# A change to a kernel

A Trainium2 kernel in raw Bass. Each change is traced through the code before it is run; then its result is given, and at the end why.

## The inputs

From the reference program:

~~~python
D_MODEL = 1024
BATCH = 1
SEQ = 256
DEPTH = 2
N_MIXERS = 2
SSM_EXPAND = 2
SSM_D_INNER = SSM_EXPAND * D_MODEL
SSM_HEADDIM = 64
SSM_N_HEADS = SSM_D_INNER // SSM_HEADDIM
SSM_N_GROUPS = 8
SSM_HEADS_PER_GROUP = SSM_N_HEADS // SSM_N_GROUPS
SSM_D_STATE = 128
SSM_CONV_K = 4
SSM_CHUNK = 128
SSM_CONV_DIM = SSM_D_INNER + 2 * SSM_N_GROUPS * SSM_D_STATE
SSM_IN_DIM = SSM_D_INNER + SSM_CONV_DIM + SSM_N_HEADS
ATTN_HEAD_DIM = 64
ATTN_N_HEADS = D_MODEL // (2 * ATTN_HEAD_DIM)
ATTN_V_DIM = 2 * ATTN_HEAD_DIM
ATTN_QKV_DIM = 3 * D_MODEL
ROT_DIM = ATTN_HEAD_DIM // 4
ROPE_THETA = 500000.0
Q_BLOCK = 128
MOE_GROUPS = 4
MOE_EXPERTS_PER_GROUP = 8
MOE_N_EXPERTS = MOE_GROUPS * MOE_EXPERTS_PER_GROUP
MOE_TOP_K = 2
MOE_D_FF = 512
MOE_BLOCK = 128
DEEPNORM_ALPHA = (2 * DEPTH) ** 0.25
DEEPNORM_BETA = (8 * DEPTH) ** -0.25
NORM_EPS = 1e-5
N_SSM_LAYERS = (DEPTH + N_MIXERS - 1) // N_MIXERS
N_ATTN_LAYERS = DEPTH // N_MIXERS
N_META = 16
EXPAND = 2
BLOCK = 128
def setup_inputs(seed=0):
    out = dict(first_inputs(seed))
    for name, value in second_inputs(seed + 1).items():
        if name != "x":
            out[name + "_2"] = value
    return out
def setup_inputs(seed=0):
    import zlib
    import numpy as np
    out = dict(_drawn_inputs(seed))
    spreads = {}
    factors = {'ssm_d': 5.437,
     'ssm_norm_w': 3.256,
     'attn_lam_k2': 3.53,
     'attn_subln_w': 5.825,
     'norm_g_2': 6.636,
     'mla_g_q_lat_2': 8.0,
     'mla_g_kv_lat_2': 8.0,
     'mla_g_qn_2': 8.0,
     'mla_g_kn_2': 8.0,
     'swa_g_qn_2': 8.0,
     'swa_g_kn_2': 8.0,
     'swa_sink_2': 8.0,
     'lru_b_a_2': 64.0,
     'lru_b_x_2': 63.924,
     'lru_conv_b_2': 8.0}
    for name, (base, spread) in spreads.items():
        noise = np.random.default_rng([zlib.crc32(name.encode()), seed]).standard_normal(out[name].shape)
        drawn = base * np.exp(spread * noise) if base else spread * noise
        out[name] = jnp.asarray(drawn.astype(out[name].dtype))
    for name, factor in factors.items():
        out[name] = (out[name] * factor).astype(out[name].dtype)
    return out
~~~

## The kernel

This version passes the check below. Parts that the changes do not touch are left out, as marked.

~~~python
import itertools
import math
from contextlib import ExitStack
import numpy as np
import concourse.bass as bass
from concourse import mybir
ALU = mybir.AluOpType
ACT = mybir.ActivationFunctionType
AXX = mybir.AxisListType.X
F32 = mybir.dt.float32
BF16 = mybir.dt.bfloat16
I32 = mybir.dt.int32
# ... lines 13 to 39 left out
    def __init__(self, sem, keys, after=None):
        self.sem, self.keys, self.raised, self.after = sem, list(keys), 0, after
# ... lines 42 to 46 left out
    def up(self, *key):
        assert self.keys[self.raised] == key, (self.keys[self.raised], key)
        assert not self.after or self.after.raised == len(self.after.keys)
        self.raised += 1
        return self.sem, 1
# ... lines 52 to 56 left out
    def up(self):
        self.n += 1
        return self.sem, 1
# ... lines 60 to 65 left out
        before, self.gone[id(b)], self.at[key] = self.gone.get(id(b)), gone, b
# ... lines 67 to 81 left out
def bc(ap, axis, n):
    a = ap.unsqueeze(axis)
    s = list(a.shape)
    s[axis] = n
    return a.broadcast_to(s)
def area(t, at, shape):
    n = int(np.prod(shape))
    ap = t[:, at:at + n]
    if len(shape) == 2:
        ap = ap.rearrange("p (a b) -> p a b", a=shape[0])
    elif len(shape) == 3:
        ap = ap.rearrange("p (a b c) -> p a b c", a=shape[0], b=shape[1])
    elif len(shape) == 4:
        ap = ap.rearrange("p (a b c d) -> p a b c d", a=shape[0], b=shape[1], c=shape[2])
    return ap
class Arena:
    def __init__(self, t, size, at=0):
        self.t, self.size, self.at = t, size, at
    def __call__(self, *shape):
        n = int(np.prod(shape))
        assert self.at + n <= self.size, (self.at, n, self.size)
        a = area(self.t, self.at, shape)
        self.at += n
        return a
def build(nc, A, out):
    ctx = ExitStack()
    with ctx:
# ... lines 109 to 114 left out
        def then(before, *ranges):
            return Sig(before.sem, each(*ranges), before)
# ... lines 117 to 137 left out
        big = sb("big", [128, 16 * 272])
        work = sb("work", [128, 7680])
# ... lines 140 to 161 left out
        vs, as_, gs = Steps(sem("dve_step")), Steps(sem("act_step")), Steps(sem("pool_step"))
# ... lines 163 to 167 left out
        ln_out = Sig(sem("ln_out"), [k + (i,) for k in NORMS for i in range(2)])
# ... lines 169 to 182 left out
        mm_y, mm_off, yv_in, off_in = sig("mm_y", G8), sig("mm_off", G8), sig("yv_in", G8), sig("off_in", G8)
# ... lines 184 to 192 left out
        silu_in, hs_in = sig("silu_in", L2, P16), sig("hs_in", L2, P16)
        gate_mm, up_mm = sig("gate_mm", L2, P16, range(2)), sig("up_mm", L2, P16, range(2))
        th_mm, hT_in, dn_mm = sig("th_mm", L2, P16), sig("hT_in", L2, P16), sig("dn_mm", L2, P16, range(2))
        ys0, ys1, spr_mm = sig("ys0", L2, P16), sig("ys1", L2, P16), sig("spr_mm", L2, P16[:-1])
        last_mm = Sig(sem("last_mm"), [(l, n, t) for l, t, n in each(L2, range(2), range(2))])
        x_pe, x_dve, x_act, x_dma = sem("x_pe"), sem("x_dve"), sem("x_act"), sem("x_dma")
        x_arrived, x_go_pe, x_go_act, x_go_sp = sem("x_arrived"), sem("x_go_pe"), sem("x_go_act"), sem("x_go_sp")
        ang_in, trig = sig("ang_in", range(2)), sig("trig", range(2))
        lp_in, lam_mm, lam_e = (sig(n, range(1)) for n in ("lp_in", "lam_mm", "lam_e"))
        QKV = [(0, w, t) for t in range(2) for w in range(3)] + [(1, 2, 0)] + [
            (1, w, t) for w in range(2) for t in range(2)] + [(1, 2, 1)]
        QKV_LOADS = [(0, 0), (0, 1), (0, 2), (1, 2), (1, 0), (1, 1)]
        qkv_mm, qkv_in = Sig(sem("qkv_mm"), QKV), Sig(sem("qkv_in"), QKV)
        roped = sig("roped", range(2), range(2))
        TQK = [(0, 0), (0, 1), (1, 0), (1, 1)]
        qkT_mm = Sig(sem("qkT_mm"), [k + (i,) for k in TQK for i in range(2)])
        qkT_in = Sig(sem("qkT_in"), qkT_mm.keys)
        sc_mm, sc_max, sc_exp = sig("sc_mm", H8, range(2)), sig("sc_max", H8), sig("sc_exp", H8, range(2))
        p_in, pT_mm, pT_in, av_mm, av_in = (sig(n, H8) for n in ("p_in", "pT_mm", "pT_in", "av_mm", "av_in"))
        sl_var, sl_rs, sl_in = sig("sl_var", range(2)), sig("sl_rs", range(2)), sig("sl_in", range(2))
        oT_mm, oT_in = sig("oT_mm", range(2), range(2)), sig("oT_in", range(2), range(2))
        ao_mm = sig("ao_mm", range(2), range(2), range(2))
        spl_abs, spl_ln = then(dt_abs, range(1)), then(dt_ln, range(1))
        ZR = [(0, 2), (0, 0), (0, 1), (1, 2), (1, 0), (1, 1)]
        z_sq, z_var, z_rs = Sig(y_sq.sem, ZR, y_sq), Sig(y_var.sem, ZR, y_var), Sig(sem("z_rs"), ZR)
        mz_in, mzT_in = then(ygT_in, range(1)), then(cs_in, range(1))
        mx_in = then(mzT_in, range(1))
        z_in = Sig(y_norm.sem, ZR[1:], y_norm)
# ... lines 221 to 227 stand in the diff
        LT = [(0, 0), (0, 1), (0, 2), (1, 0), (1, 1)]
        lT_mm, lT_in = Sig(sem("lT_mm"), LT), Sig(sem("lT_in"), LT)
        rz_mm, rz_in = then(mm_S, range(2)), then(sc_max, range(2))
        eg_mm, eg_in = then(rz_mm, range(16)), then(expa_e, range(16))
        PQ = [(u, t) for u in U8 for t in range(2 if 0 < u < 4 else 3)]
        pq_mm, pk_mm = Sig(mm_y.sem, PQ, mm_y), Sig(mm_off.sem, [k for k in PQ if k[0] < 5], mm_off)
        pq_in = Sig(sem("pq_in"), [(u, t) for u in U8 for t in range(2 if u else 3)])
        pk_in = Sig(sem("pk_in"), [k for k in pq_in.keys if k[0] < 5])
        pq_m, pk_m, kp_u = then(dte_d, range(4, 8)), then(e_sub, (4,)), sig("kp_u", range(4))
        NR = [(0, 0), (1, 0)] + [x for u in range(1, 8) for x in ([(0, u), (1, u)] if u <= 4 else [(0, u)])]
        nr_sq, nr_var, nr_rs, nr_in = (Sig(sem(n), NR) for n in ("nr_sq", "nr_var", "nr_rs", "nr_in"))
        TU = [(i, u, j) for i, u in NR for j in range(3 if u < 4 else 2)]
        tu_mm, tu_in = Sig(sem("tu_mm"), TU), Sig(sem("tu_in"), TU)
        es_mm = Sig(mm_seg.sem, [(u, j, t) for u in U8 for j in range(2) for t in range(2 if j else 3)], mm_seg)
        es_exp = then(nega_e, U8, range(2), range(3))
        es_max, sk_exp, ep_in = sig("es_max", U8, range(2)), sig("sk_exp", range(4, 8), range(2)), sig("ep_in", U8, range(2))
        tp_mm = sig("tp_mm", U8, range(2), range(3))
        tp_a = Sig(sem("tp_a"), [(u, j, k) for u in U8 for j in range(2) for k in ((0, 1, 2) if u < 4 else (0, 2))])
        tp_v = Sig(sem("tp_v"), [(u, j, 1) for u in range(4, 8) for j in range(2)])
        ev_mm, ev_in, mv_in = sig("ev_mm", U8, range(2)), sig("ev_in", U8, range(2)), then(acT_in, range(1, 4))
        EO = [(0, 0, t, i) for t in range(2) for i in range(2)] + [(0, 8, 0, 0), (0, 8, 1, 0), (0, 0, 2, 0)] + [
            (0, 8, 0, 1), (0, 8, 1, 1), (0, 8, 2, 0)] + [
            (1, k, t, 0) for k in (0, 8) for t in ((2, 0, 1) if k else range(3))]
        eo_mm = Sig(sem("eo_mm"), EO)
        eo_in = Sig(sem("eo_in"), [(0, 0), (0, 1), (0, 2), (1, 2), (1, 0), (1, 1)])
        oc_mm, og_mm, lr_mm = then(mm_conv, G8, range(2)), then(mm_z, G8, range(2)), then(tr_x, G8, G8)
        OUT = ((0, 0, 0, 512), (0, 1, 0, 512), (1, 0, 0, 512), (1, 1, 0, 256), (1, 1, 256, 256))
        oo_mm = Sig(mm_cb.sem, [(k, n, t, c) for k in (0, 8) for n, t, c, _ in OUT], mm_cb)
        oc_in, sq_in, b_in, y_in = then(conv, G8, range(2)), then(xd_in, G8), then(dec_d, G8), then(dec_in, G8)
        oo_in = Sig(yv_in.sem, [x[0:3] for x in OUT], yv_in)
        og_in, lr_in, lt_in = then(zs_in, G8, range(2)), then(mx_in, G8, G8), then(Bl_in, G8)
        la_in, rt_in, ix_in = then(dec_e, G8), then(S0_in, G8), then(y_rs, G8)
# ... lines 260 to 282 left out
        AHEAD = [[("qkv", 0, 0), ("qkv", 0, 1), ("qkv", 0, 2), ("qkv", 1, 2), ("qkv", 1, 0)],
                 [("lat", 0), ("lat", 1), ("eg", 0), ("uq", 0), ("ukv",)]]
# ... lines 285 to 308 left out
        ring.add(("lat", 0), 1, lat_mm(1, 0), E)
        ring.add(("lat", 1), 1, lat_mm(1, 1), E)
# ... lines 311 to 333 left out
        ygT = area(big, 0, (16, 256))
# ... lines 335 to 338 left out
        m = Arena(work, 7680)
# ... lines 340 to 349 left out
        gm, mx, mi, fi, s4 = m(2, 4), m(2, 8), m(2, 8), m(2, 8), m(2, 8)
        mxg, fe = m(2, 8), m(2, 8)
        wres, wtmp = m(2, 32), m(2, 32)
        m = Arena(work, 7680)
        S, SW, SWT = m(2, 2, 128), m(2, 2, 128), m(2, 2, 128)
        Sb = m(512).bitcast(BF16).rearrange("p (i t n) -> p i t n", i=2, t=2)
        xgT, sg, hs, hT = m(2, 8, 256), m(512), m(512), m(4, 128)
        rest = xgT[:, 1].rearrange("p k n -> p (k n)").rearrange("p (t n) -> p t n", t=2)
        ys, hb = area(big, 0, (1024,)), big[:, 1024:4096].bitcast(BF16).rearrange("p (i t n) -> p i t n", i=3, t=2)
        mst = small[:, 696:700]
        gx, hx, hTx = area(big, 2048, (512,)), area(big, 2560, (512,)), area(big, 3072, (4, 128))
        m = Arena(small, 704)
        cosT, sinT, ang, a2 = m(2, 8), m(2, 8), m(2, 8), m(2, 8)
        pf, lp, lam = m(2), m(2), m(4)
        mxs, sums, ss = [m(2, 2), m(2, 2)], [m(2, 2), m(2, 2)], m(4, 2)
        u4 = [m(2, 64) for _ in range(4)]
        m = Arena(work, 7680)
        qs, ks_, vs_ = m(2, 512), m(2, 512), [m(2, 512), m(2, 512)]
        ae = [m(2, 384), m(2, 384)]
        aT, osb = [m(3, 128), m(3, 128)], m(4, 2, 128)
        oT = area(big, 0, (8, 256))
        qT = [area(big, 2048, (4, 256)), area(big, 3072, (4, 256))]
        kT = [area(ring_t[:, NSLOT - 1, :], i * 1024, (4, 256)) for i in range(2)]
        m = Arena(small, 704)
        m(32)
        zss, zrs = m(3, 2), m(4)
        s2 = [m(3, 2), m(3, 2)]
        mxn, sm, esk = [m(3), m(3)], [m(3), m(3)], m(3)
        spl, sp2, sp3 = m(32), m(32), m(32)
# ... lines 379 to 385 stand in the diff
        lat, junk = area(work, m.at, (3, 704)), area(work, m.at + 2112, (384,))
        sqb_q, uq = m(3, 2, 192), m(3, 2, 64)
        es, pt = [m(3, 272), m(3, 272)], [m(3, 272), m(3, 272)]
        RQ, RK = m(3, 2, 64), m(3, 2, 64)
        tail = ring_t[:, NSLOT - 2:NSLOT, :].rearrange("p s n -> p (s n)")
        m = Arena(tail, 8192)
        UQ, UK = m(3, 2, 192), m(3, 2, 192)
        vb = [m(3, 2, 128), m(3, 2, 128)]
        QN, KN = [m(2, 272), m(2, 272)], [m(2, 272), m(2, 272)]
        QR, KR = [m(272), m(272)], [m(272), m(272)]
        QM, KM, VM = m(3, 4, 16), m(3, 4, 16), m(2, 128)
        yT = area(big, 0, (16, 272))
        rt = lnb[:, :, :].rearrange("p a b -> p (a b)")
        squares = [sqb_q, area(rt, 576, (3, 2, 192))]
        cM, sM = area(rt, 0, (3, 32)), area(rt, 96, (3, 32))
        cS, sS = area(rt, 192, (3, 64)), area(rt, 384, (3, 64))
        m = Arena(work, 7680)
        xc, sgt = [m(2, 272), m(2, 272)], [m(2, 272), m(2, 272)]
        rr, tu, hf = [m(2, 2, 272), m(2, 2, 272)], m(2, 2, 272), m(2, 2, 272)
        m = Arena(tail, 8192)
        ii, aa, tt = ([m(2, 2, 272), m(2, 2, 272)] for _ in range(3))
        def flat(x):
            return x.rearrange("p a b c -> p (a b c)")
        gate_b, up_b, th_b, row_b = ps[0], ps[1], ps[1], ps[2:4]
        def swt_b(p):
            return ps[0] if p else ps[1]
        macc = [[ps[4], ps[5]], [ps[6], ps[7]]]
        oacc = [[ps[2], ps[3]], [ps[7], ps[5]]]
        ab, eb, ob = Banks(ps), Banks(ps), Banks(ps)
# ... lines 415 to 422 left out
        def tensor_in(e, g, part):
# ... lines 424 to 426 left out
            half, j = part // 2, part % 2
# ... lines 428 to 447 left out
        def tensor_scan(e, g, part):
            i = g % 2
            BT, CT = cs[:, i, 2, :], cs[:, i, 3, :]
            if part == 0:
# ... lines 452 to 465 left out
            elif part == 1:
# ... lines 467 to 477 left out
                if g:
                    e.wait_ge(*off_in(g - 1))
                e.matmul(ps[6][:, 0:256], Bl, xde, start=True, stop=True).then_inc(*mm_S.up(g))
            elif part == 2:
# ... lines 482 to 510 left out
        def tensor_router(e, l, bank, turn, idle):
# ... lines 512 to 514 left out
            for t in range(2):
# ... lines 516 to 522 left out
                if l == 0 and t == 0:
                    e.wait_ge(*mz_in(0))
# ... lines 525 to 646 left out
        X_PE = [(t, what) for t in range(2) for what in ("u", "T", "d0", "d1")]
# ... lines 648 to 670 left out
        def tensor_crowded(e, l, i, x):
# ... lines 672 to 674 left out
            for t in range(2):
# ... lines 676 to 681 left out
                last.then_inc(*xp.up(t, "T"))
# ... lines 683 to 693 left out
        def vector_crowded(e, l, i, x):
            xp, xd, xa = Sig(x_pe, X_PE), Sig(x_dve, X_DVE), Sig(x_act, X_ACT)
            for t in range(2):
# ... lines 697 to 701 left out
                e.wait_ge(*xp(t, "T"))
# ... lines 703 to 861 left out
        def meta_proj(e, b, lhs, rhs, ks, cols, start=True, stop=True):
            ks = list(ks)
            for k in ks:
                j = k % 4
                i = e.matmul(b[32 * j:32 * j + 16, 0:cols], lhs(k), rhs(k), start=start and k < ks[0] + 4,
# ... lines 867 to 897 left out
        def tensor_scale_rows(e, t):
            b, gone = eb.take(("rz", t), rz_in(t))
            if gone:
                e.wait_ge(*gone)
            e.wait_ge(*z_in(0, t))
            e.matmul(b[:, 0:128], ones[:, :], zdiag[t], start=True, stop=True).then_inc(*rz_mm.up(t))
        def tensor_latent(e, s):
            a0, n, dT = ((0, 384, cqT), (384, 256, ckT))[s]
            e.wait_ge(*l_in(1))
            for j in range(n // 128):
# ... lines 908 to 910 left out
                e.transpose(b[:, 256:272], lat[0:16, 2, a0 + j * 128:a0 + (j + 1) * 128], ident[0:16, 0:16])
            for j in range(n // 128):
                for t in range(2):
                    last = e.transpose(eb["lT", s, j][:, t * 128:(t + 1) * 128],
                                       lat[:, t, a0 + j * 128:a0 + (j + 1) * 128], ident)
                last.then_inc(*lT_mm.up(s, j))
        def tensor_rows(e, name, u, wv, cols, evict, evict_m, done):
            for t in range(3):
# ... lines 919 to 921 left out
                if t < 2:
                    last = project(e, b[:, 0:cols], lambda k: xT[:, k, t * 128:(t + 1) * 128], wv, range(8))
                else:
                    last = meta_proj(e, b, lambda k: mzT[:, k, :], wv, range(8), cols)
# ... lines 926 to 980 left out
        def tensor_turn_unit(e, i, u):
            U, UR = ((UQ, RQ), (UK, RK))[i]
# ... lines 983 to 985 left out
            if u > 3:
                for j in range(2):
# ... lines 988 to 990 left out
                    e.transpose(b[:, 256:272], U[0:16, 2, j, 0:128], ident[0:16, 0:16])
                for j in range(2):
                    for t in range(2):
                        last = e.transpose(eb["tu", i, u, j][:, t * 128:(t + 1) * 128], U[:, t, j, 0:128], ident)
                    last.then_inc(*tu_mm.up(i, u, j))
                return
            for j in range(3):
# ... lines 998 to 1000 left out
                for t in range(2 if u else 3):
                    s = U[:, t, j, 0:128] if j < 2 else UR[:, t].rearrange("p j d -> p (j d)")
# ... lines 1003 to 1055 left out
        def tensor_even_values(e, u, js):
            for j in js:
# ... lines 1058 to 1064 left out
            for j in js:
# ... lines 1066 to 1069 left out
                v = VM[0:16, x, :] if u == 0 else vb[u % 2 if u < 4 else 0][0:16, 2, x, :]
                e.matmul(eb["ev", u, j][:, 0:272], v, pt[j][0:16, 2, :], start=False, stop=True).then_inc(*ev_mm.up(u, j))
        def tensor_even_out(e, n, k0, t, part=None):
            if k0 == 0 and not part:
                b, gone = eb.hold(("eo", n, t))
                if gone:
                    e.wait_ge(*gone)
            b = eb["eo", n, t]
            if t == (2 if n and k0 else 0) and not part:
                e.wait_ge(*ring("eo", n, k0))
                e.wait_ge(*(ev_in(3, 1) if k0 == 0 else ev_in(6, 1)))
            if (n, k0, t, part) in ((0, 8, 0, 1), (1, 8, 2, None)):
                e.wait_ge(*ev_in(7, 1))
            wv = kview(8, 512)(ring.view("eo", n, k0))
            cut = 6 if k0 else 4
            ks = range(8) if part is None else range(cut, 8) if part else range(cut)
            nt = 16 if t == 2 else 128
            first, final = k0 == 0 and ks[0] == 0, k0 == 8 and ks[-1] == 7
            if t == 2:
                last = meta_proj(e, b, lambda k: yT[:, k0 + k, 256:272], lambda k: wv[:, k, :], ks, 512, first, final)
            else:
                last = project(e, b[:, :], lambda k: yT[:, k0 + k, t * 128:t * 128 + nt], lambda k: wv[:, k, :], ks,
                               first, final)
            last.then_inc(*eo_mm.up(n, k0, t, part or 0))
            if k0 == 8 and n == 0 and part != 0:
                eb.give(b, eo_in(n, t))
        def tensor_even(e):
            e.wait_ge(*mzT_in(0))
            for t in (2, 0, 1):
# ... lines 1099 to 1106 stand in the diff
                    b, gone = eb.take(("lat", t, c), lat_in(t, c) if t < 2 else lat_m(c))
                    if gone:
                        e.wait_ge(*gone)
                    if t == 2:
                        e.wait_ge(*ring("lat", c))
                    wv = kview(8, cols)(ring.view("lat", c))
                    if t < 2:
                        for n in range(2):
                            e.wait_ge(*zT_in(0, t, n))
                            last = project(e, b[:, 0:cols], lambda k: xTu[t][:, k, :],
                                           lambda k: wv[:, k, :], range(4 * n, 4 * n + 4), n == 0, n == 1)
                    else:
# ... lines 1119 to 1124 stand in the diff
            tensor_gate(e, 0)
            tensor_gate(e, 1)
            tensor_latent(e, 0)
            tensor_gate(e, 2, range(4))
            tensor_proj_q(e, 0)
            tensor_latent(e, 1)
            tensor_gate(e, 2, range(4, 8))
            tensor_proj_kv(e, 0)
            tensor_gate(e, 3)
            tensor_turn_unit(e, 0, 0)
            tensor_gate(e, 4)
            tensor_turn_unit(e, 1, 0)
            for u in range(4):
                tensor_proj_q(e, u + 1)
                tensor_even_scores(e, u, 0)
                tensor_even_scores(e, u, 1)
                tensor_proj_kv(e, u + 1)
                tensor_even_turn_p(e, u, 0)
                tensor_gate(e, 2 * u + 5)
                tensor_even_turn_p(e, u, 1)
                tensor_gate(e, 2 * u + 6, range(4))
                tensor_even_values(e, u, (0, 1))
                tensor_gate(e, 2 * u + 6, range(4, 8))
                tensor_turn_unit(e, 0, u + 1)
                tensor_turn_unit(e, 1, u + 1)
            for u in range(4, 8):
                tensor_even_scores(e, u, 0)
                tensor_even_scores(e, u, 1)
                if u < 7:
# ... lines 1154 to 1270 left out
        def tensor(e):
# ... lines 1272 to 1301 left out
            for g in range(8):
                for part in range(4):
                    tensor_scan(e, g, part)
                    if g == 7:
                        tensor_out(e, 0, part // 2, part % 2)
                    elif part < 3:
                        tensor_in(e, g + 1, 2 * part)
                        tensor_in(e, g + 1, 2 * part + 1)
# ... lines 1310 to 1348 left out
        def scalar_mamba(e):
# ... lines 1350 to 1396 left out
            e.activation(hm[0:16], hm[0:16], ACT.Copy, scale=mst[0:16, 0:1]).then_inc(*mz_in.up(0))
# ... lines 1398 to 1541 left out
        def scalar_square(e, s, t, n):
            e.wait_ge(*(eo_in(n, t) if s else ln_out("f1", t, n)))
            e.activation(zt[t][:, n * 512:(n + 1) * 512] if s else zjunk[2 * t + n], hrows(t)[:, n * 512:(n + 1) * 512], ACT.Square, scale=1.0 / 32,
# ... lines 1545 to 1548 left out
        def two(b, a0):
            return b[:, a0:a0 + 256].rearrange("p (j d) -> p j d", j=2)
# ... lines 1551 to 1565 left out
        def scalar_norm(e, i, u):
            last, T = 1 if u else 2, 2 if 0 < u < 4 else 3
# ... lines 1568 to 1576 left out
            D = 192 if u < 4 else 128
            e.activation(squares[i][:, 0:T, :, 0:D], (UQ, UK)[i][:, 0:T, :, 0:D], ACT.Square).then_inc(*nr_sq.up(i, u))
# ... lines 1579 to 1593 left out
            e.wait_ge(*es_max(u, j))
            for t in range(3):
                r, b = (mrows(j), eb["es", u, 0, 2]) if t == 2 else (slice(0, 128), eb["es", u, j, t])
                e.activation(es[j][r, t, :], b[r, 0:272], ACT.Exp, bias=mxn[j][r, t:t + 1],
                             scale=128 ** -0.5 if u >= 4 else 192 ** -0.5,
                             accum_out=sm[j][r, t:t + 1]).then_inc(*es_exp.up(u, j, t))
            if u >= 4:
                e.activation(esk, esk, ACT.Exp).then_inc(*sk_exp.up(u, j))
        def scalar_even_turned_p(e, u, j):
            for kt in ((0, 1, 2) if u < 4 else (0, 2)):
                nk = 16 if kt == 2 else 128
                e.wait_ge(*tp_mm(u, j, kt))
                e.copy(pt[j][0:nk, kt, :], eb["tp", u, j, kt][0:nk, 0:272]).then_inc(*tp_a.up(u, j, kt))
        def scalar_latent_sums(e, t):
            for s, (a0, n) in enumerate(((0, 384), (384, 256))):
                e.wait_ge(*as_())
                i = e.activation(junk[:, 0:n], lat[:, t, a0:a0 + n], ACT.Square, scale=n ** -0.5,
                                 accum_out=s2[0][:, t, s:s + 1])
                i.then_inc(*(l_sq.up(t) if s else as_.up()))
        def scalar_latent(e, s):
            n, gname, dT = ((384, "gq", cqT), (256, "gkv", ckT))[s]
            for j in range(n // 128):
                e.wait_ge(*lT_mm(s, j))
                e.activation(dT[:, j, 0:272], eb["lT", s, j][:, 0:272], ACT.Copy, scale=C(gname, j)).then_inc(*lT_in.up(s, j))
        def scalar_even(e):
            e.copy(xT[:, :, 256:272], mzT[:, :, :]).then_inc(*mx_in.up(0))
            for t in range(2):
                for n in range(2):
                    scalar_square(e, 0, t, n)
# ... lines 1623 to 1636 stand in the diff
            scalar_gate(e, 0)
            scalar_gate(e, 1)
            scalar_latent(e, 0)
            scalar_proj_q(e, 0)
            scalar_latent(e, 1)
            scalar_norm(e, 0, 0)
            scalar_gate(e, 2)
            scalar_proj_kv(e, 0)
            scalar_norm(e, 1, 0)
            scalar_gate(e, 3)
            scalar_turned_unit(e, 0, 0)
            scalar_gate(e, 4)
            scalar_turned_unit(e, 1, 0)
            for u in range(4):
                scalar_proj_q(e, u + 1)
                scalar_even_scores(e, u, 0)
                scalar_even_scores(e, u, 1)
                scalar_norm(e, 0, u + 1)
                scalar_proj_kv(e, u + 1)
                scalar_even_turned_p(e, u, 0)
                scalar_norm(e, 1, u + 1)
                scalar_gate(e, 2 * u + 5)
                scalar_even_turned_p(e, u, 1)
                scalar_gate(e, 2 * u + 6)
                scalar_turned_unit(e, 0, u + 1)
                scalar_turned_unit(e, 1, u + 1)
            for u in range(4, 8):
                scalar_even_scores(e, u, 0)
                scalar_even_scores(e, u, 1)
# ... lines 1666 to 1746 left out
        def vector_mamba(e):
# ... lines 1748 to 1754 left out
            e.tensor_tensor(dt, ps[4][:, 0:64].rearrange("p (t n) -> p t n", t=2), bc(R("dt_bias"), 1, 2),
# ... lines 1756 to 1764 left out
            e.tensor_tensor(dtA, dt, bc(nega, 1, 2), ALU.mult).then_inc(*dtA_in.up(0))
# ... lines 1766 to 1774 left out
            for g in range(8):
# ... lines 1776 to 1789 left out
                e.tensor_tensor(xdt.rearrange("p t (h q) -> p t h q", h=4), x4, bc(dt[:, :, hs_], 3, 64),
                                ALU.mult).then_inc(*vs.up())
                e.tensor_tensor(xde.rearrange("p (h q) -> p h q", h=4), x4[:, 0], bc(dte[:, hs_], 2, 64),
                                ALU.mult).then_inc(*vs.up())
                e.tensor_tensor(xD.rearrange("p t (h q) -> p t h q", h=4), x4,
                                bc(bc(R("ssm_d")[:, hs_], 1, 2), 3, 64), ALU.mult).then_inc(*xd_in.up(g))
                if g < 7:
                    vector_conv(e, g + 1, 0)
                if g == 0:
                    for t in range(2):
                        e.wait_ge(*mm_seg(t))
                        e.tensor_tensor(dec[:, t], ps[4 + t][:, :].rearrange("p (h l) -> p h l", h=4),
                                        bc(acum[:, t, hs_], 2, 128), ALU.subtract).then_inc(*dec_d.up(g, t))
                e.wait_ge(*mm_cb(g))
                e.wait_ge(*Bl_in(g))
                for t in range(2):
                    e.wait_ge(*dec_e(g, t))
                    e.tensor_tensor(dec[:, t], dec[:, t], bc(ps[1][:, 128 + 128 * t:256 + 128 * t], 1, 4),
# ... lines 1808 to 1816 left out
                e.tensor_tensor(xde.rearrange("p (h q) -> p h q", h=4),
                                ps[6][:, 0:256].rearrange("p (h q) -> p h q", h=4),
                                bc(expa[:, 1, hs_], 2, 64), ALU.mult).then_inc(*off_in.up(g))
                e.wait_ge(*off_in(g))
# ... lines 1821 to 1871 left out
        def vector_route(e, l, bank):
            iota = R("iota")
            e.memset(gl, LOW).then_inc(*vs.up())
            for t in range(2):
# ... lines 1876 to 1885 left out
                e.scalar_tensor_tensor(out=e4, in0=bc(gm[:, t, :], 2, 8), scalar=-LOW,
# ... lines 1887 to 1894 left out
            e.tensor_tensor(gl[:, :, 0:4], gl[:, :, 0:4], bc(mxg[:, :, 0], 2, 4), ALU.subtract).then_inc(*g_sub.up(l))
            e.tensor_tensor(s4[:, :, 3], mx[:, :, 1], mx[:, :, 0], ALU.subtract).then_inc(*e_sub.up(l))
        def vector_gates(e, l):
            iota32 = bc(R("iota")[:, 0:32], 1, 2)
            e.wait_ge(*g_exp(l))
            e.tensor_reduce(s4[:, :, 1], gl[:, :, 0:4], AXX, ALU.add).then_inc(*vs.up())
            e.tensor_tensor(oh, iota32, bc(fe[:, :, 1], 2, 32), ALU.is_equal).then_inc(*vs.up())
# ... lines 1902 to 1910 left out
            e.tensor_tensor(wg, tmp, bc(s4[:, :, 6], 2, 32), ALU.mult).then_inc(*vs.up())
            e.wait_ge(*vs())
            e.tensor_tensor(oh, oh, bc(s4[:, :, 7], 2, 32), ALU.mult).then_inc(*vs.up())
# ... lines 1914 to 2003 left out
        def vector_rope(e, hg, w):
            v4 = (qs, ks_)[w].rearrange("p t (c d) -> p t c d", c=8)
            r1, r2 = v4[:, :, :, 0:8], v4[:, :, :, 8:16]
            cb_, sb_ = bc(cosT, 2, 8), bc(sinT, 2, 8)
# ... lines 2008 to 2044 left out
        def vector_attention(e):
# ... lines 2046 to 2052 left out
            e.tensor_tensor(ang, bc(pf, 2, 8), bc(R("inv"), 1, 2), ALU.mult).then_inc(*vs.up())
# ... lines 2054 to 2082 left out
        def vector_subln(e, hg):
# ... lines 2084 to 2086 left out
            e.tensor_tensor(osb, osb, bc(ss, 3, 128), ALU.mult).then_inc(*sl_in.up(hg))
        def vector_meta_sum(e, x, dst, parts, done):
            for j, part in enumerate(parts):
                if j == 0 and x is None:
                    a = e.tensor_copy(dst, part)
                else:
                    if j:
                        e.wait_ge(*vs())
                    a = e.tensor_tensor(dst, x if j == 0 else dst, part, ALU.add)
                a.then_inc(*(done if done and j == 3 else vs.up()))
# ... lines 2097 to 2103 left out
        def vector_rms_scaled(e, t):
            e.wait_ge(*rz_mm(t))
            e.tensor_tensor(xT[:, :, 128 * t:128 * t + 128], xTu[t], bc(eb["rz", t][:, 0:128], 1, 8),
# ... lines 2107 to 2110 left out
        def vector_rms_turned(e, s, t):
            gname, nt = ("ng0", "ng1")[s], (128, 128, 16)[t]
            c0 = 128 * t if s == 0 else (16, 144, 0)[t]
            for n in range(2):
                e.wait_ge(*z_mm(s, t, n))
                o = xT[:, 4 * n:4 * n + 4, c0:c0 + nt] if s else xTu[t][:, 4 * n:4 * n + 4, :]
                e.tensor_tensor(o, eb["z", s, t, n][:, :].rearrange("p (k t) -> p k t", k=4)[:, :, 0:nt],
                                bc(C(gname, 4 * n, 4), 2, nt), ALU.mult).then_inc(*zT_in.up(s, t, n))
        def vector_latent_var(e, t):
            e.wait_ge(*l_sq(t))
            e.tensor_scalar(s2[0][:, t, :], s2[0][:, t, :], EPS2, None, ALU.add).then_inc(*l_var.up(t))
        def vector_latent(e, t):
            e.wait_ge(*l_rs(t))
            if t < 2:
                e.wait_ge(*lat_in(t, 1))
            if t == 2:
                e.wait_ge(*cleared(0))
            for u in (range(4) if t == 2 else range(1)):
                r, to = (slice(0, 16), mrows(u)) if t == 2 else (slice(0, 128), slice(0, 128))
                e.tensor_copy(kp[to, t, :], lat[r, t, 640:704]).then_inc(*(kp_in.up(0) if t == 1 else vs.up()))
            for s, (a0, n) in enumerate(((0, 384), (384, 256))):
                e.tensor_scalar(lat[:, t, a0:a0 + n], lat[:, t, a0:a0 + n], s2[0][:, t, s:s + 1], None,
                                ALU.mult).then_inc(*(l_in.up(t) if s else vs.up()))
        def vector_norm(e, i, u):
            T = 2 if 0 < u < 4 else 3
            U, UR, ss2, sq = (x[:, 0:T] for x in (*((UQ, RQ), (UK, RK))[i], s2[0], squares[i]))
            D, ro, half = (192, 128, 32) if u < 4 else (128, 0, 64)
            grow = R(("mgq", "mgk")[i] if u < 4 else ("sgq", "sgk")[i])
            ct, st_ = (cM, sM) if u < 4 else (cS, sS)
            e.wait_ge(*nr_sq(i, u))
# ... lines 2141 to 2150 stand in the diff
            f = squares[i].rearrange("p t j d -> p (t j d)")
            v = [area(f, k * 384, (3, 2, half))[:, 0:T] for k in range(3)] + [uq[:, 0:T, :, 0:half]]
            e.wait_ge(small_in, 32)
            e.tensor_tensor(v[0], x1, c_, ALU.mult).then_inc(*vs.up())
            e.tensor_tensor(v[1], x2, s_, ALU.mult).then_inc(*vs.up())
            e.tensor_tensor(v[2], x1, s_, ALU.mult).then_inc(*vs.up())
            e.tensor_tensor(v[3], x2, c_, ALU.mult).then_inc(*vs.up())
            e.wait_ge(*vs())
            if ro:
                x1, x2 = UR[:, :, :, 0:half], UR[:, :, :, half:2 * half]
            e.tensor_tensor(x1, v[0], v[1], ALU.subtract).then_inc(*vs.up())
            e.tensor_tensor(x2, v[2], v[3], ALU.add).then_inc(*nr_in.up(i, u))
        def vector_meta_values(e, u):
            if u > 1:
                e.wait_ge(*ev_mm(u - 2, 1))
            e.wait_ge(*pk_in(0, 2))
            e.tensor_copy(vb[u % 2][0:16, 2, :, :], VM[mrows(u), :, :]).then_inc(*mv_in.up(u))
        def vector_even_scores(e, u, j):
            wide = u >= 4
            scale = 128 ** -0.5 if wide else 192 ** -0.5
            for t in range(3):
                r, at = (mrows(j), 0) if t == 2 else (slice(0, 128), j)
                e.wait_ge(*es_mm(u, at, t))
                e.tensor_reduce(mxn[j][r, t:t + 1], eb["es", u, at, t][r, 0:272], AXX, ALU.max).then_inc(*vs.up())
            e.wait_ge(*vs())
            if wide:
                snk = R("sink")[:, 2 * (u - 4) + j:2 * (u - 4) + j + 1]
                e.tensor_scalar(mxn[j], mxn[j], scale, snk, ALU.mult, ALU.max).then_inc(*vs.up())
                e.wait_ge(*vs())
# ... lines 2180 to 2187 left out
            e.wait_ge(*es_exp(u, j, 2))
            e.reciprocal(sm[j], sm[j]).then_inc(*vs.up())
            e.wait_ge(*vs())
            for t in range(3):
                r = mrows(j) if t == 2 else slice(0, 128)
                a = e.tensor_scalar(es[j][r, t, :], es[j][r, t, :], sm[j][r, t:t + 1], None, ALU.mult)
                a.then_inc(*(ep_in.up(u, j) if t == 2 else vs.up()))
        def vector_even_turned_p(e, u, j):
            e.wait_ge(*tp_mm(u, j, 1))
            e.tensor_copy(pt[j][:, 1, :], eb["tp", u, j, 1][:, 0:272]).then_inc(*tp_v.up(u, j, 1))
        def vector_values(e, u, j):
            hd = 2 * u + j
            e.wait_ge(*ev_mm(u, j))
            e.wait_ge(*eg_in(hd))
            e.tensor_tensor(yT[:, hd, :], yT[:, hd, :], eb["ev", u, j][:, 0:272], ALU.mult).then_inc(*ev_in.up(u, j))
        def vector_pq_meta(e, u):
            e.wait_ge(*pq_mm(u, 2))
            vector_meta_sum(e, None, UQ[0:16, 2, :, 0:128],
                            [two(eb["pq", u, 2][32 * j:32 * j + 16], 0) for j in range(4)], pq_m.up(u))
        def vector_even_res(e, n, t):
            e.wait_ge(*eo_mm(n, 8, t, 1 if n == 0 and t < 2 else 0))
            hh, b = hrows(t)[:, n * 512:(n + 1) * 512], eb["eo", n, t]
            if t == 2:
                e.wait_ge(late, 80)
            if t < 2:
                e.tensor_tensor(hh, hh, b[:, :], ALU.add).then_inc(*eo_in.up(n, t))
            else:
                vector_meta_sum(e, hh[0:16], hh[0:16], [b[32 * j:32 * j + 16, :] for j in range(4)], eo_in.up(n, t))
# ... lines 2216 to 2227 stand in the diff
            vector_residual(e, 1, 1, macc[1], done)
            vector_stats(e, 1, 1)
# ... lines 2230 to 2248 stand in the diff
            vector_norm(e, 0, 0)
            vector_norm(e, 1, 0)
            for u in range(4):
                if u == 3:
                    vector_pq_meta(e, 4)
                vector_even_scores(e, u, 0)
                vector_even_scores(e, u, 1)
                vector_norm(e, 0, u + 1)
                if u < 3:
                    vector_meta_values(e, u + 1)
                if u == 3:
                    e.wait_ge(*pk_mm(4, 2))
                    b = eb["pk", 4, 2]
                    vector_meta_sum(e, None, UK[0:16, 2, :, 0:128], [two(b[32 * j:32 * j + 16], 0) for j in range(4)], None)
                    vector_meta_sum(e, None, vb[0][0:16, 2, :, :], [two(b[32 * j:32 * j + 16], 256) for j in range(4)],
                                    pk_m.up(4))
                vector_norm(e, 1, u + 1)
                vector_values(e, u, 0)
                vector_values(e, u, 1)
            for u in range(4, 8):
                vector_even_scores(e, u, 0)
                vector_even_scores(e, u, 1)
                if u < 7:
                    vector_pq_meta(e, u + 1)
                vector_even_turned_p(e, u, 0)
                if u < 7:
                    vector_norm(e, 0, u + 1)
                vector_values(e, u, 0)
# ... lines 2277 to 2380 left out
        def gpsimd(e):
# ... lines 2382 to 2405 left out
            for u in range(5):
                T = 2 if 0 < u < 4 else 3
                if u:
                    pool_rsqrt(e, s2[0][:, 0:T], nr_var(0, u), nr_rs.up(0, u))
                else:
                    pool_rsqrt(e, s2[0], nr_var(0, 0), nr_rs.up(0, 0))
                if u < 4:
                    e.wait_ge(*kp_in(0))
                    e.wait_ge(*pk_mm(u, T - 1))
                    e.tensor_copy(UK[:, 0:T, :, 128:192], bc(kp[:, 0:T], 2, 2)).then_inc(*kp_u.up(u))
                pool_rsqrt(e, s2[0][:, 0:T], nr_var(1, u), nr_rs.up(1, u))
# ... lines 2417 to 2420 left out
            for cb in range(8):
                e.wait_ge(*lr_in(cb, 7))
                e.wait_ge(*oc_in(cb, 1))
                e.tensor_tensor(ii[cb % 2], ii[cb % 2], bc(xc[cb % 2], 2, 2), ALU.mult).then_inc(*ix_in.up(cb))
# ... lines 2425 to 2439 left out
        def sync(e):
# ... lines 2441 to 2472 left out
            sync_load(e, A["w_lat0"], "lat", 0)
            sync_load(e, A["w_lat1"], "lat", 1)
# ... lines 2475 to 2515 left out
def host_layout(I):
    f = np.float32
    D = {}
    c = np.ascontiguousarray
    D["x"] = I["x"]
    p, q = np.arange(128)[:, None], np.arange(128)[None, :]
    D["cF"] = c(np.stack([(p == q), (p <= q), (p < q)], 1).astype(f))
# ... lines 2523 to 2527 left out
    D["cB"] = bits(cb)
# ... lines 2529 to 2537 left out
    D["swm"] = bits(sw)
    col = np.zeros((128, NCOL), f)
    def put(name, a):
        b, w = COLS[name]
        a = np.asarray(a).reshape(w, -1).T
# ... lines 2543 to 2557 left out
    D["col"] = col
# ... lines 2559 to 2566 left out
    D["row"] = row
    D["pos"] = c(I["positions"].reshape(2, 128).T.astype(np.int32))
    D["lnp"] = c(np.stack([np.stack([I["ln_mix_g"][0], I["ln_mix_b"][0]]), np.stack([I["ln_ffn_g"][0], I["ln_ffn_b"][0]]),
                           np.stack([I["ln_mix_g"][1], I["ln_mix_b"][1]]), np.stack([I["ln_ffn_g"][1], I["ln_ffn_b"][1]])]))
    wr = np.concatenate([I["moe_w_group"], I["moe_w_expert"]], axis=2)
    D["wr"] = c(wr.reshape(2, 8, 128, 36).transpose(2, 0, 1, 3).reshape(128, 576))
    def rows(w, *cols):
        w = np.concatenate([w[:, a:b] for a, b in cols], axis=1) if cols else w
        return w.reshape(-1, 128, w.shape[1]).transpose(1, 0, 2).reshape(128, -1)
    w = I["ssm_w_in"][0]
    D["wdt"] = rows(w, (6144, 6176))
    D["w_z0"] = rows(w, (0, 256))
    D["w_x0"] = np.stack([rows(w, (n, n + 128)) for n in (2048, 2176)])
    D["w_xz"] = np.stack([rows(w, (256 * g, 256 * g + 256), (2048 + 256 * g, 2304 + 256 * g)) for g in range(1, 8)])
    D["w_bc"] = np.stack([rows(w, (4096 + 256 * g, 4352 + 256 * g), (5120 + 256 * g, 5376 + 256 * g)) for g in range(4)])
    def halves(w):
        return np.stack([rows(w[k:k + 1024], (n, n + 512)) for k in range(0, w.shape[0], 1024) for n in (0, 512)])
    D["ssm_out"] = halves(I["ssm_w_out"][0])
    D["attn_out"] = np.stack([rows(I["attn_w_o"][0][k:k + 512]) for k in (0, 512)])
    D["even_out"], D["odd_out"] = halves(I["even_w_out_2"][0]), halves(I["odd_w_out_2"][0])
    w = I["attn_w_qkv"][0]
    D["w_qkv"] = np.stack([rows(w, (x * 1024 + hg * 512, x * 1024 + hg * 512 + 512)) for hg in range(2) for x in range(3)])
    for name, key in (("wg", "moe_w_gate"), ("wu", "moe_w_up")):
        D[name] = I[key].reshape(2, 16, 2, 2, 4, 128, 512).transpose(0, 1, 3, 5, 2, 4, 6).reshape(2, 16, 2, 128, 4096)
    w = I["moe_w_down"]
    D["wd"] = w.reshape(2, 16, 2, 4, 128, 2, 512).transpose(0, 1, 5, 4, 2, 3, 6).reshape(2, 16, 2, 128, 4096)
    D["meta"] = I["meta_tokens_2"]
    w = I["even_w_in_2"][0]
    D["w_lat0"], D["w_lat1"], D["w_skv"] = rows(w, (0, 512)), rows(w, (512, 704)), rows(w, (1728, 2240))
    D["w_eg"] = np.stack([rows(w, (n, n + 512)) for n in range(2240, 4288, 512)])
    D["w_sq"] = np.stack([rows(w, (n, n + 512)) for n in (704, 1216)])
    w = I["mla_w_uq_2"][0].reshape(384, 1536)
    D["w_uq"] = np.stack([rows(w, (n, n + 768)) for n in (0, 768)])
    D["w_ukv"] = rows(I["mla_w_ukv_2"][0].reshape(256, 2048))
    w = I["odd_w_in_2"][0]
    D["w_odd"] = np.stack([rows(w, (256 * g, 256 * g + 256), (2048 + 256 * g, 2304 + 256 * g)) for g in range(8)])
    w = np.stack([I["lru_w_a_2"][0], I["lru_w_x_2"][0]])
    D["w_lru"] = w.reshape(2, 2, 2, 8, 128, 128).transpose(2, 4, 0, 1, 3, 5).reshape(2, 128, 4096)
# ... lines 2605 to 2612 left out
    D["rope"] = c(np.concatenate([*rope(64), *rope(128)], axis=1))
    return D
def kernel(**inputs):
# ... lines 2616 to 2618 left out
    I = {k: np.asarray(v) for k, v in inputs.items()}
    D = host_layout(I)
    nc = _bacc.Bacc("TRN2", target_bir_lowering=False, num_devices=1, dynamic_dma_scratch_size=512)
    arrays, aps = {}, {}
    for name, a in D.items():
# ... lines 2624 to 2630 left out
~~~

## The check

Each version is built for the chip and then run in the instruction-level simulator with its race detector on. The run must end, and the outputs must be finite and agree with the reference within bounds. A version can fail by a data race, a semaphore race, a deadlock, NaN or inf, wrong values, a read of memory that it has not written, or a refusal by the build. The simulator fills memory that was never written with NaN and refuses most reads of bytes that still belong to an earlier tile.

## Change 1, to the kernel above

~~~diff
--- before.py
+++ after.py
@@ -221,7 +221,7 @@
         z_mm = Sig(tr_y.sem, [k + (n,) for k in ZR for n in range(2 if k[0] or k[1] < 2 else 1)], tr_y)
         zT_in = Sig(gated.sem, [k + (n,) for k in ZR[1:] for n in range(2)], gated)
         lat_mm = Sig(out_mm.sem, each((2, 0, 1), range(2)), out_mm)
-        lat_in, lat_m = then(mz_in, range(2), range(2)), then(off_in, (1, 0))
+        lat_in, lat_m = then(mz_in, range(2), range(2)), then(off_in, (0, 1))
         kp_in, hm_zero = then(dtA_in, range(1)), then(sl_rs, range(1))
         cleared = then(hm_zero, range(1))
         l_sq, l_var, l_rs, l_in = (sig(n, (2, 0, 1)) for n in ("l_sq", "l_var", "l_rs", "l_in"))
@@ -379,7 +379,7 @@
         zt = [area(work, 4608 + t * 1024, (1024,)) for t in range(3)]
         xTu = [area(work, 4608 + t * 1024, (8, 128)) for t in range(2)]
         zdiag = [area(work, 6656 + t * 128, (128,)) for t in range(2)]
-        zjunk = [area(work, 2112 + i * 512, (512,)) for i in range(4)]
+        zjunk = [area(big, 1024 + i * 512, (512,)) for i in range(4)]
         m = Arena(work, 7680)
         kp = m(3, 64)
         cqT, ckT = m(3, 384), m(2, 384)
@@ -1099,8 +1099,6 @@
                 if t == 0:
                     tensor_warm(e, row_b[0], 4)
                     tensor_rms(e, 0, 0)
-                if t == 1:
-                    tensor_scale_rows(e, 0)
                 for c, (a0, cols) in enumerate(((0, 512), (512, 192))):
                     if t == 0 and c == 1:
                         tensor_rms(e, 0, 1)
@@ -1119,6 +1117,7 @@
                         last = meta_proj(e, b, lambda k: mzT[:, k, :], lambda k: wv[:, k, :], range(8), cols)
                     last.then_inc(*lat_mm.up(t, c))
                     if t == 1 and c == 0:
+                        tensor_scale_rows(e, 0)
                         tensor_scale_rows(e, 1)
             e.wait_ge(*mx_in(0))
             e.wait_ge(*rz_in(1))
@@ -1623,14 +1622,15 @@
             e.wait_ge(*hm_zero(0))
             e.dma_start(hm[0:16], A["meta"]).then_inc(late, 16)
             e.dma_start(rt[:, 0:576], A["rope"]).then_inc(small_in, 16)
-            e.wait_ge(*lat_m(0))
-            scalar_latent_sums(e, 2)
             for t in range(2):
                 for c, (a0, cols) in enumerate(((0, 512), (512, 192))):
                     e.wait_ge(*lat_mm(t, c))
                     e.wait_ge(*z_rs(0, t))
                     e.activation(lat[:, t, a0:a0 + cols], eb["lat", t, c][:, 0:cols], ACT.Copy,
                                  scale=zrs[:, t:t + 1]).then_inc(*lat_in.up(t, c))
+                if t == 0:
+                    e.wait_ge(*lat_m(1))
+                    scalar_latent_sums(e, 2)
                 e.wait_ge(*lat_in(t, 1))
                 e.wait_ge(*l_sq(0 if t else 2))
                 scalar_latent_sums(e, t)
@@ -2141,10 +2141,10 @@
             e.tensor_reduce(ss2, sq[:, :, :, 0:D], AXX, ALU.add).then_inc(*vs.up())
             e.wait_ge(*vs())
             e.tensor_scalar(ss2, ss2, 1.0 / D, EPS2, ALU.mult, ALU.add).then_inc(*nr_var.up(i, u))
+            e.tensor_tensor(U[:, :, :, 0:D], U[:, :, :, 0:D], bc(bc(grow, 1, 2), 1, T), ALU.mult).then_inc(*vs.up())
+            e.wait_ge(*vs())
             e.wait_ge(*nr_rs(i, u))
             e.tensor_tensor(U[:, :, :, 0:D], U[:, :, :, 0:D], bc(ss2, 3, D), ALU.mult).then_inc(*vs.up())
-            e.wait_ge(*vs())
-            e.tensor_tensor(U[:, :, :, 0:D], U[:, :, :, 0:D], bc(bc(grow, 1, 2), 1, T), ALU.mult).then_inc(*vs.up())
             e.wait_ge(*vs())
             x1, x2 = U[:, :, :, ro:ro + half], U[:, :, :, ro + half:ro + 2 * half]
             c_, s_ = bc(ct[:, 0:T], 2, 2), bc(st_[:, 0:T], 2, 2)
@@ -2216,12 +2216,18 @@
         def vector_even(e):
             def done(t, n):
                 return last_mm(1, n, t)
-            def meta_latents(c):
+            def meta_latents(c, js):
                 a0, cols = ((0, 512), (512, 192))[c]
-                e.wait_ge(*lat_mm(2, c))
-                vector_meta_sum(e, None, lat[0:16, 2, a0:a0 + cols],
-                                [eb["lat", 2, c][32 * j:32 * j + 16, 0:cols] for j in range(4)], lat_m.up(c))
+                if js[0] == 0:
+                    e.wait_ge(*lat_mm(2, c))
+                for j in js:
+                    o, part = lat[0:16, 2, a0:a0 + cols], eb["lat", 2, c][32 * j:32 * j + 16, 0:cols]
+                    if j:
+                        e.wait_ge(*vs())
+                    a = e.tensor_tensor(o, o, part, ALU.add) if j else e.tensor_copy(o, part)
+                    a.then_inc(*(lat_m.up(c) if j == 3 else vs.up()))
             vector_ln(e, "f1", 0, macc[0], done)
+            meta_latents(0, (0,))
             vector_rms_turned(e, 0, 0)
             vector_residual(e, 1, 0, macc[1], done)
             vector_stats(e, 1, 0)
@@ -2230,19 +2236,20 @@
             vector_rms_var(e, 0, 0)
             vector_ln_var(e, "f1", 1)
             vector_ln_gain(e, "f1", 1)
+            meta_latents(0, (1,))
             vector_ln_bias(e, "f1", 1)
             for a in (mxn[0], mxn[1], sm[0], sm[1]):
                 e.memset(a, 1.0).then_inc(*vs.up())
             vector_rms_turned(e, 0, 1)
+            meta_latents(0, (2, 3))
             vector_rms_diag(e, 0)
             vector_rms_var(e, 0, 1)
-            meta_latents(1)
-            meta_latents(0)
+            meta_latents(1, range(4))
             vector_rms_diag(e, 1)
+            vector_latent_var(e, 2)
+            vector_latent(e, 2)
             vector_rms_scaled(e, 0)
             vector_rms_scaled(e, 1)
-            vector_latent_var(e, 2)
-            vector_latent(e, 2)
             for t in range(2):
                 vector_latent_var(e, t)
                 vector_latent(e, t)
~~~

### Trace

1. The diff, hunk by hunk.
 - `lat_m` takes key order (0, 1) on the `off_in` semaphore.
 - `zjunk` moves from work 2112..4160 to big 1024..3072.
 - `tensor_scale_rows(e, 0)` moves from before ("lat",1,0) to after it, touching the `eb` bank order.
 - `scalar_even` runs the meta sums after the t=0 latent copies, behind `lat_m(1)`.
 - `vector_norm` multiplies by `grow` before waiting for `nr_rs`.
 - `meta_latents` is split by `js` and spread through `vector_even`. `vector_latent_var(e, 2)` and `vector_latent(e, 2)` move ahead of `vector_rms_scaled`.

2. Do the raises of `lat_m` follow the new key order? The vector calls are (0,(0,)), (0,(1,)), (0,(2,3)), (1,range(4)). The raise is at `j == 3`, so `lat_m.up(0)` precedes `lat_m.up(1)`, and the assert in `Sig.up` holds. Scalar now waits for `lat_m(1)`, the later count, which covers both halves of `lat[0:16, 2]`.

3. Is the split sum ordered with itself? The Trainium skill's VectorE page warns that the DRAIN after every DVE op does not make a same-engine read-after-write safe. Piece j=0 is a `tensor_copy` that raises `vs`. Before j=1, `e.wait_ge(*vs())` asks for the current step total, which includes that copy and anything later. The pieces at j=2 and j=3 each wait again. Each add has one PSUM input, `part`, and one SBUF input, `o`, so only one tensor operand comes from PSUM. The c=1 sum starts with a copy at columns 512..704, disjoint from c=0.

4. What lies under the early write? In the even arena `kp` is 192, `cqT` 1152 and `ckT` 768 elements, so `lat` starts at 2112 and its t=2 row at 3520. The c=0 write covers work 3520..4032. In the MoE arena `S`, `SW`, `SWT` and `Sb` take 512 each, and `xgT` is 2048..6144, so the write lands on `xgT[0]`. The write waits for `lat_mm(2, 0)`. The tensor queue issues that after layer 1's last matmuls, and the tensor page says matmuls complete in program order, so earlier PE reads of `xgT` are over. `SWT`, 1024..1536, is not touched.

5. Would the old `zjunk` have clashed? Its pieces 2 and 3 spanned 3136..4160, over the early t=2 write, and the t=1 squares run later than that write. The move removes this clash. Does the new place clash? big 1024..3072 held `hb` and part of `gx`, `hx`. `ys` is 0..1024 and is not included. `scalar_square` waits for `ln_out("f1", t, n)`, which follows `last_mm(1, n, t)`, and gather reads of `hb` by PE precede that in its stream. What may remain unread while the t=0 squares run is the t=1 half of the last spread, from `ys` and `SWT`, both outside.

6. Does `yT`, at big 0..4352, meet the junk? The gates run after the latent phase. Scalar has passed `z_rs(0, t)` by then, which follows the variance of the squares for both t, so the junk writes are finished.

7. Can vector hang at the first piece, before `vector_residual(e, 1, 0, ...)`? The question is whether ("lat",2,0) needs a bank that this residual frees. In the old order `vector_rms_turned(e, 0, 0)` also stood before that residual and waits for `z_mm(0, 0, n)`. `tensor_rms(e, 0, 0)` comes after both t=2 projections on PE. The old order therefore needed `lat_mm(2, 0)` before the residual as well, and the new wait asks for no more.

8. Bank turns. With eight banks, the takes are lat20, lat21, two z00, lat00, two z01, lat01, then lat10, rz0, rz1, lat11, if banks turn in order (the class body is left out). On that order lat10 waits for `lat_m(0)` and rz0 for `lat_m(1)`. Vector raises both after `vector_rms_turned(e, 0, 1)`, whose matmuls stand earlier on PE. rz0 also needs `z_in(0, 0)` from `vector_rms_diag(e, 0)`, and rz1 needs the second diag. Neither diag is placed behind `rz_mm`. Keys of `rz_mm` still rise 0, 1.

9. The moved `vector_latent(e, 2)`: is there a circle? It needs `l_rs(2)`, which needs `l_var(2)`, then `l_sq(2)`. Scalar reaches that sum after copying lat00 and lat01, needing `lat_mm(0, 1)` and `z_rs(0, 0)`. PE issues lat01 after `tensor_rms(e, 0, 1)` and before any scale row. Nothing in that chain needs `rz_in`. `cleared(0)` was awaited before too, but after `vector_rms_scaled`; Pool's lines for it are left out. Even if it waited for the last latent matmul, that needs the two diags, which vector has issued.

10. The `l_*` orders: keys are (2, 0, 1). Scalar runs sums(2), then `e.wait_ge(*l_sq(2))` and sums(0), then sums(1). Vector does var 2, 0, 1. All match. The sum reads all 128 partitions of `lat[:, 2]`, and partitions 16 and up hold older `xgT` bytes instead of junk squares. Those bytes were earlier matmul operands and are ordered through PE, and their sums feed only their own rows.

11. `vector_norm`: the early multiply changes U before `nr_rs`. Scalar's square reads U and raises `nr_sq`, awaited first, so that reader is done. The square covers D=192, including Pool's columns 128..192 of `UK`, though its wait for `kp_u` is left out. Of what `vector_norm` uses, `pool_rsqrt` touches only `s2[0]`. The second multiply follows a `vs()` wait and the `nr_rs` wait, and the rotation follows another `vs()`. `ss2` was computed from the unscaled squares, so (U·g)·r equals (U·r)·g up to rounding, for u=0, 3 and 7 alike.

12. Weighing. The riskiest new access is the early write of `lat[0:16, 2, 0:512]` over `xgT[0]`, closed by `e.wait_ge(*lat_mm(2, c))` with PE completion order. Next is `zjunk` in `big`, closed by `ln_out` behind `last_mm`. Some risk stays in left-out users of `big` and in Pool's order. No fault follows from the printed lines, so a pass is expected.

Verdict before the run: it passes the check (chance of passing: 82 in 100).

### Result

The version passed the check. It also gave the right result on a Trainium2 chip.

## Why change 1 passed

A near version failed with a data race:

~~~text
RaceCondition: Single-core race (core 0)
READ(work) without proper synchronization with prior op WRITE(work) which is Activation instruction #387, but this READ is only synchronized with Activation instructions through #386.
Prior Instruction I-11282 : ACT Activation wait:S[ln_out]>=15 out=[dt.float32@work_set+3136:[[7680, 128], [1, 512]], dt.float32@small_set+34:[[704, 128], [1, 1]]] in=[dt.float32@h_set+1024:[[2048, 128], [1, 512]], 0, 0.03125, 0] func=ActivationFunctionType.Square  update:S[act_step]++1
[cut]
~~~

From that version to this one:

~~~diff
--- before.py
+++ after.py
@@ -380,5 +380,5 @@
         xTu = [area(work, 4608 + t * 1024, (8, 128)) for t in range(2)]
         zdiag = [area(work, 6656 + t * 128, (128,)) for t in range(2)]
-        zjunk = [area(work, 2112 + i * 512, (512,)) for i in range(4)]
+        zjunk = [area(big, 1024 + i * 512, (512,)) for i in range(4)]
         m = Arena(work, 7680)
         kp = m(3, 64)
~~~

The weakest place is the early meta sum. `lat` starts at 192 + 1152 + 768 = 2112 in `work`, so its t=2 row starts at 3520 and the c=0 half is 3520..4032. The c=0 sum now runs in pieces after `vector_ln` and before `vector_rms_diag(e, 0)`, and its last pieces have no printed wait on Activation's squares for t=1.

With the old `zjunk`, piece 2 was 3136..3648 and piece 3 was 3648..4160, both over the partial sum. The near version's message names that write: a Square to `work_set+3136`, 512 long, reading `h_set+1024`, which is t=1, n=0. The reader is cut off. It is likely one of the adds in `meta_latents(0, ...)`, which read `o` back with no wait on that square. The only lines that differ are the `zjunk` definition.

Placed at `area(big, 1024 + i * 512, (512,))` the squares take `big` 1024..3072 and touch no part of `lat`. The kernel before the change called both meta sums after `vector_rms_var(e, 0, 1)`, likely behind the squares' signal (its body is left out), so the shared bytes did no harm there.

The rule, that a read must be ordered after an overlapping write on another engine, comes from the message.

The trace in hindsight. Step 5 decided it: it found the overlap of the old `zjunk` with the early t=2 write, and the near version's message bears this out. Its words "part of `gx`, `hx`" are false: `gx` is 2048..2560 and `hx` 2560..3072, both wholly inside 1024..3072. The same sentence names `hb` whole, but `hb` is 1024..4096, so only part of it lies there. No other false number was found. Step 5's account of readers of `hb`, step 6's of `yT`, step 8's bank turns, step 9's Pool order and step 10's claim that the old `xgT` bytes were matmul operands rest partly on left-out lines; the pass shows only that the simulator reported no fault in this run, and the right result on the chip is reported separately.

To carry over. When a sum is started earlier so that its partial result stays in memory longer, list every scratch buffer that aliases those bytes over the whole new span, and check each writer against the later pieces that read the partial result back.
